# A change to a kernel

A Trainium2 kernel in raw Bass. Each change is traced through the code before it is run; then its result is given, and at the end why.

## The inputs

From the reference program:

~~~python
D_MODEL = 1024
BATCH = 1
SEQ = 2048
DEPTH = 1
DEC_BATCH = 8
DEC_SEQ = 16
PAST_LEN = 1024
CHUNK = 64
D_MIX = D_MODEL
D_A = D_MIX // 2
A_GROUPS = 4
A_GROUP_DIM = D_A // A_GROUPS
GMLP_CHUNK = 128
D_B = D_MIX - D_A
B_HEADS = 8
B_HEAD_DIM = D_B // B_HEADS
CONV_WIDTH = 4
LRU_C = 8.0
N_GROUPS = 4
EXPERTS_PER_GROUP = 8
N_EXPERTS = N_GROUPS * EXPERTS_PER_GROUP
TOP_K_INNER = 2
D_EXPERT = D_MODEL // 2
MOE_BLOCK = 128
EPS = 1e-6
kernel_name = "hymba_gmlp_rglru_hier_moe_stream_step"
~~~

The reference program's inputs, by name, type and shape:

~~~text
x_prompt: float32 [1, 2048, 1024]
x_sample: float32 [8, 16, 1024]
state_conv: float32 [1, 8, 3, 512]
state_rglru: float32 [1, 8, 512]
norm1_g: float32 [1, 1024]
w_in: float32 [1, 1024, 2048]
gmlp_ln_g: float32 [1, 512]
gmlp_ln_b: float32 [1, 512]
gmlp_w_s: float32 [1, 4, 128, 128]
gmlp_b_s: float32 [1, 4, 128]
conv_w: float32 [1, 4, 512]
conv_b: float32 [1, 512]
lru_w_a: float32 [1, 8, 64, 64]
lru_b_a: float32 [1, 8, 64]
lru_w_x: float32 [1, 8, 64, 64]
lru_b_x: float32 [1, 8, 64]
lru_lambda: float32 [1, 512]
w_out: float32 [1, 1024, 1024]
norm2_g: float32 [1, 1024]
router_group_w: float32 [1, 1024, 4]
router_group_b: float32 [1, 4]
router_expert_w: float32 [1, 1024, 32]
router_expert_b: float32 [1, 32]
expert_w_gate: float32 [1, 32, 1024, 512]
expert_w_up: float32 [1, 32, 1024, 512]
expert_w_down: float32 [1, 32, 512, 1024]
final_norm_g: float32 [1024]
~~~

## The kernel

This version passes the check below. Parts that the changes do not touch are left out, as marked.

~~~python
from contextlib import ExitStack
import concourse.bass as bass
from concourse import mybir
ALU = mybir.AluOpType
ACT = mybir.ActivationFunctionType
AX = mybir.AxisListType
F32 = mybir.dt.float32
U32 = mybir.dt.uint32
I32 = mybir.dt.int32
BF16 = mybir.dt.bfloat16
P = 128
D = 1024
KD = D // P
DA = 512
NC = DA // P
GT = 2
G = GT * P
SEQ = 2048
NPG = SEQ // G
STREAMS, FRAMES = 8, 16
NTOK = SEQ + STREAMS * FRAMES
NTILE = NTOK // P
TAPS = 4
NG, EPG = 4, 8
NE = NG * EPG
DE = 512
KE = DE // P
SIZES = (180, 156, 140, 132, 128)
CH = SIZES[0]
HF = CH // 2
CPE = -(-NTOK // CH)
SLOTS = CPE * CH
TMIN = 66
NW = NE + 1
EPS = 1e-6
GELU_C = 0.7978845608028654
BANKS = 8
BANK = 512
N_PAD = 96
RG = 4
# ... lines 41 to 51 left out
    def bank(self, seg, job):
        return self.where[seg, job][0]
    def before(self, seg, it, job):
        b, u = self.where[seg, job]
        return it * self.per[seg][b] + (self.first[seg][b] + u)
# ... lines 57 to 66 left out
PAIRS = range(KD // 2)
JOBS = PsumJobs([
# ... lines 69 to 79 left out
def squares(g, what, t):
    if what == "in":
        if isinstance(g, int) and g == 0:
            return t
        return (g - 1) * 2 * GT + GT + t
    if isinstance(g, int) and g >= NPG - 1:
        return (NPG - 1) * 2 * GT + GT + 1 + (g - NPG + 1) * GT + t
    return g * 2 * GT + 2 * GT + t
def hymba_step(nc, a):
    with ExitStack() as ctx:
        def sb(name, shape, dt=F32):
            return ctx.enter_context(nc.sbuf_tensor(name, shape, dt))
        def sem(name):
            return ctx.enter_context(nc.semaphore(name))
        acc = nc.dram_tensor("acc_rows", [NTOK, D], F32).ap()
        h2_rows = nc.dram_tensor("h2_rows", [NTOK, D], F32).ap()
        table = nc.dram_tensor("slot_table", [NE * SLOTS + CH, 2], U32).ap()
# ... lines 97 to 101 left out
        xa, xr = rows_m[:, 0], rows_m[:, 1]
# ... lines 103 to 105 left out
        h2 = catT.rearrange("p k n -> p (k n)").rearrange("p (t d) -> p t d", t=GT)
# ... lines 107 to 114 left out
        g1b = sb("g1b", [P, D])
        g2b = sb("g2b", [P, D])
# ... lines 117 to 122 left out
        rw = sb("rw", [P, KD, NG + NE])
        rb = sb("rb", [P, NG + NE])
        ident = sb("ident", [P, P])
        before = sb("before", [P, P], BF16)
# ... lines 127 to 136 left out
        mhalf = sb("mhalf", [P, NC])
        pad = sb("pad", [P, N_PAD])
        ssq = sb("ssq", [P, RG])
        rstd = sb("rstd", [P, RG])
# ... lines 141 to 177 left out
        idx_out = sb("idx_out", [HF, 2, 2], U32)
        idx_nx = sb("idx_nx", [HF, 2, 2], U32)
        idx_y = sb("idx_y", [HF, 2, 2], U32)
# ... lines 181 to 187 left out
        part = gate_m[0:HF, 0:2].rearrange("p a b c -> p (a b c)").rearrange("p (h d) -> p h d", h=2)
        yfin = gate_m[0:HF, 2:4].rearrange("p a b c -> p (a b c)").rearrange("p (h d) -> p h d", h=2)
# ... lines 190 to 198 left out
        ysb = w_out[0:HF, o:o + 2 * D].rearrange("p (h d) -> p h d", h=2)
        o += 2 * D
        junk = w_out[0:HF, o:o + D]
        tinit = aT.rearrange("p a b -> p (a b)")[:, 0:2 * CH].bitcast(U32).rearrange("p (n t) -> p n t", t=2)
        ps = [ctx.enter_context(nc.psum_tensor(f"ps{b}", [P, BANK], F32)) for b in range(BANKS)]
# ... lines 204 to 236 left out
        h2_ready = [sem(f"h2_ready{t}") for t in range(GT)]
# ... lines 238 to 251 left out
        plan_ready = sem("plan_ready")
        w_loaded = [[sem(f"w_loaded{i}{x}") for x in ("gu", "d")] for i in range(2)]
        ix_loaded = sem("ix_loaded")
        xg_loaded = sem("xg_loaded")
        sg_ready = sem("sg_ready")
        nx_loaded = sem("nx_loaded")
        io_ready = sem("io_ready")
        part_loaded = sem("part_loaded")
        part_stored = sem("part_stored")
        iy_ready = sem("iy_ready")
        ysq_ready = sem("ysq_ready")
        yms_ready = sem("yms_ready")
        yrs_ready = sem("yrs_ready")
        yfin_ready = sem("yfin_ready")
        y_stored = sem("y_stored")
        moe_carry = sem("moe_carry")
        fg_loaded = sem("fg_loaded")
        def wait(eng, s, value):
            if not (isinstance(value, int) and value <= 0):
                eng.wait_ge(s, value)
        def wait_full(eng, seg, it, job):
            eng.wait_ge(psum_full[JOBS.bank(seg, job)], JOBS.before(seg, it, job) + 1)
            return ps[JOBS.bank(seg, job)]
        def wait_free(eng, seg, it, job):
            wait(eng, psum_read[JOBS.bank(seg, job)], JOBS.before(seg, it, job))
            return ps[JOBS.bank(seg, job)]
        def wait_out(eng, seg, it, job):
            eng.wait_ge(psum_read[JOBS.bank(seg, job)], JOBS.before(seg, it, job) + 1)
        def full(seg, job):
            return psum_full[JOBS.bank(seg, job)]
        def read(seg, job):
            return psum_read[JOBS.bank(seg, job)]
        pads = iter(range(N_PAD))
        def carry(eng):
            n = next(pads)
            return eng.tensor_tensor(pad[:, n:n + 1], mhalf[:, 0:1], mhalf[:, 0:1], ALU.mult)
        N_CONST = 12
        def size_ends(eng):
            return [0] + [eng.value_load(plan[0:1, 2 * P + k:2 * P + k + 1], min_val=2 * k + 2, max_val=P - 2)
                          for k in range(len(SIZES))]
        def pair(bank, size):
            return bank[:, 0:2 * CH].rearrange("p (k n) -> p k n", n=CH)[:, :, 0:size]
        block = ctx.enter_context(nc.Block())
        @block.sync
        def _(sp):
            def load_x(g, t, dst, s):
                sp.dma_start(dst[:, t], a["x"].rearrange("(n p) d -> n p d", p=P)[bass.ds(g * GT + t, 1)]
                             .rearrange("a p d -> p (a d)")).then_inc(s[t], 16)
            for t in range(GT):
                load_x(0, t, xa, xa_loaded)
            sp.dma_start(g1b[:], a["norm1_g"].broadcast_to([P, D])).then_inc(g1_loaded, 16)
            early = [
                (cw[:], a["conv_w"]), (cb[:], a["conv_b"]), (lam[:], a["lam"]),
# ... lines 305 to 307 left out
            for dst, src in early:
                sp.dma_start(dst, src).then_inc(conv_loaded, 16)
            win = a["w_in"].rearrange("(k p) n -> p k n", p=P)
            def load_w(lo):
                sp.dma_start(w_in_v[:, :, lo:lo + DA], win[:, :, lo:lo + DA]).then_inc(w1_loaded[lo // DA], 16)
# ... lines 313 to 320 left out
            small = [
                (lngb[:], a["ln_g"].broadcast_to([P, DA])), (lnbb[:], a["ln_b"].broadcast_to([P, DA])),
                (bsb[:], a["b_s"].rearrange("a (g t) -> a g t", g=NC).broadcast_to([P, NC, P])),
                (wsT[:], a["w_sT"].rearrange("g s t -> s g t")),
                (g2b[:], a["norm2_g"].broadcast_to([P, D])),
                (rb[:], a["router_b"].broadcast_to([P, NG + NE])),
                (rw[:, :, 0:NG], a["router_gw"].rearrange("(p k) n -> p k n", p=P)),
                (rw[:, :, NG:NG + NE], a["router_ew"].rearrange("(p k) n -> p k n", p=P)),
            ]
            for dst, src in small:
                sp.dma_start(dst, src).then_inc(const_dma, 16)
            load_w(3 * DA)
            for s in range(STREAMS):
                r = slice(FRAMES * s, FRAMES * (s + 1))
# ... lines 335 to 344 left out
            for q in range(4):
                sp.dma_start(tv[q], tinit[0:NE * CPE // 4].rearrange("p n t -> p (n t)")).then_inc(table_ready, 16)
            sp.dma_start(table[NE * SLOTS:].rearrange("(a n) c -> a (n c)", a=1),
                         tinit[0:1].rearrange("p n t -> p (n t)")).then_inc(table_ready, 16)
            sp.dma_start(w_out_v, a["w_out"].rearrange("(k p) n -> p k n", p=P)).then_inc(const_w2, 16)
            def rows(dst, g, t):
                n = g * GT + t
                return dst[0:NTOK].rearrange("(n p) d -> n p d", p=P)[bass.ds(n, 1)].rearrange("a p d -> p (a d)")
            def group(seg, it, g, nxt, tiles):
                for t in range(nxt):
                    if t == 0:
                        wait_full(sp, seg, it, "xT3")
                    load_x(g + 2, t, xa, xa_loaded)
                for t in range(tiles):
                    wait_out(sp, seg, it, f"o{t}1")
                    sp.dma_start(rows(acc, g, t), xr[:, t]).then_inc(acc_stored[t], 16)
                for t in range(tiles):
                    sp.wait_ge(h2_ready[t], g + 1)
                    sp.dma_start(rows(h2_rows, g, t), h2[:, t]).then_inc(h2_stored[t], 16)
            def next_xr(seg, it, g, tiles):
                for t in range(tiles):
                    sp.wait_ge(h2_stored[t], 16 * g)
                    sp.wait_ge(acc_stored[t], 16 * g)
                    load_x(g, t, xr, xr_loaded)
# ... lines 369 to 385 left out
                sp.dma_start(a["conv_s"][:, c], xbs[:, c, :, FRAMES:FRAMES + TAPS - 1]).then_inc(state_out, 16)
            sp.wait_ge(h_ready, NPG + 1)
            sp.dma_start(a["h_s"], h0s[:]).then_inc(state_out, 16)
            wait_full(sp, "last", 0, "u1")
            def gate_up(e, i):
                for dst, src in ((wg_e[i], a["w_gate"]), (wu_e[i], a["w_up"])):
                    sp.dma_start(dst.rearrange("p k f -> p (k f)"), src.rearrange("e (p k) f -> e p (k f)", p=P)[bass.ds(e, 1)]
                                 .rearrange("a p n -> p (a n)")).then_inc(w_loaded[i][0], 16)
            def down(e, i):
                sp.dma_start(wd_e[i], a["w_down"].rearrange("e (f p) d -> e p f d", p=P)[bass.ds(e, 1)]
                             .rearrange("a p f d -> p (a f) d")).then_inc(w_loaded[i][1], 16)
            gate_up(0, 0)
            down(0, 0)
            group("last", 0, NPG, 0, 1)
            sp.wait_ge(xn_ready, GT * NPG + 1)
            sp.dma_start(g1b[:], a["final_g"].broadcast_to([P, D])).then_inc(fg_loaded, 16)
            sp.wait_ge(acc_stored[0], 16 * (NPG + 1))
            sp.wait_ge(h2_stored[0], 16 * (NPG + 1))
            wait_out(sp, "plan", 0, "plan")
            chunks = sp.value_load(plan[0:1, 2 * P + len(SIZES) - 1:2 * P + len(SIZES)], min_val=2 * len(SIZES), max_val=P - 2)
            def expert(q):
                return sp.value_load(plan[0:1, bass.ds(q, 1)], min_val=0, max_val=NE - 1)
# ... lines 408 to 410 left out
            with sp.Fori(2, chunks, 2) as q:
                for i in range(2):
                    e = expert(q + i)
                    wait_full(sp, "chunk", q + i - 2, f"gu{KE - 1}")
                    gate_up(e, i)
                    wait_full(sp, "chunk", q + i - 2, f"y{KD // 2 - 1}")
                    down(e, i)
            sp.wait_ge(state_out, 16 * (NC + 4))
# ... lines 419 to 423 left out
        def _(pool):
            def made(ins, s=const_pool):
                ins.then_inc(s, 1)
            pool.nop().then_inc(pay_free, 1)
            nc.gpsimd.memset(ident[:], 0.0).then_inc(pool_link, 1)
            nc.gpsimd.memset(before[:], 1.0).then_inc(pool_link, 1)
            nc.gpsimd.memset(mhalf[:], -0.5).then_inc(pool_link, 1)
            nc.gpsimd.memset(each[:], 1.0).then_inc(pool_link, 1)
            pool.wait_ge(pool_link, 4)
            made(nc.gpsimd.affine_select(out=ident[:], in_=ident[:], compare_op=ALU.not_equal, fill=1.0, base=0,
# ... lines 434 to 463 left out
            def scatter(n, t):
                pool.wait_ge(slot_ready, n + 1)
                carry(pool)
                for k in range(2):
                    pool.indirect_dma_start(table, bass.IndirectOffsetOnAxis(ap=slot[:, t, k:k + 1], axis=0),
                                            pay[:, t, k, :], None).then_inc(scattered, 16)
            def group(g, tiles, prev, ahead):
                for t in range(tiles):
                    pool.wait_ge(var_ready, g * GT + t + 1)
                    carry(pool)
                    nc.gpsimd.tensor_scalar(vrs[:, t], vmv[:, t, :, 1], EPS, None, ALU.add).then_inc(vrs_link, 1)
                    pool.wait_ge(vrs_link, g * GT + t + 1)
                    nc.gpsimd.tensor_tensor(vrs[:, t], vrs[:, t], mhalf[:], ALU.pow).then_inc(vrs_ready, 1)
                for t in range(ahead):
                    root(t, squares(g + 1, "in", t))
                for t in range(prev):
                    scatter((g - 1) * GT + t, t)
                for t in range(tiles):
                    root(GT + t, squares(g, "x1", t))
                if prev:
                    pool.wait_ge(scattered, 16 * 2 * GT * g)
                    pool.nop().then_inc(pay_free, 1)
# ... lines 486 to 492 left out
            pool.wait_ge(scattered, 16 * 2 * NTILE)
            def load_index_at(row, dst, s):
                pool.dma_start(dst[:], table[bass.ds(row, CH)].rearrange("(p h) c -> p h c", h=2)).then_inc(s, 16)
            def gather():
                for h in range(2):
                    pool.indirect_dma_start(xg[:, h, :], None, h2_rows,
                                            bass.IndirectOffsetOnAxis(ap=idx_in[:, h, 0:1], axis=0),
                                            bounds_check=NTOK - 1, oob_is_err=False).then_inc(xg_loaded, 16)
            load_index_at(0, idx_in, ix_loaded)
            load_index_at(0, idx_nx, nx_loaded)
# ... lines 503 to 509 left out
            chunks = pool.value_load(plan[0:1, 2 * P + len(SIZES) - 1:2 * P + len(SIZES)], min_val=2 * len(SIZES), max_val=P - 2)
            def load_index(q, dst, s):
                row = pool.value_load(plan[0:1, bass.ds(q + P, 1)], min_val=0, max_val=NE * SLOTS)
                load_index_at(row, dst, s)
            def carried(n):
                pool.wait_ge(moe_carry, n)
                carry(pool).then_inc(moe_carry, 1)
            pool.wait_ge(xg_loaded, 32)
            load_index(1, idx_in, ix_loaded)
            pool.wait_ge(ix_loaded, 32)
            wait_full(pool, "pre", 0, "xT3")
            gather()
            for h in range(2):
                pool.dma_start(idx_y[:, h, :], table[0:CH].rearrange("(p h) c -> p h c", h=2)[:, h, :]).then_inc(y_stored, 16)
            pool.nop().then_inc(yrs_ready, 1)
            pool.nop().then_inc(moe_carry, 1)
            with pool.Fori(0, chunks) as q:
                pool.wait_ge(nx_loaded, 16 * q + 16)
                carried(5 * q + 1)
                nc.gpsimd.tensor_copy(idx_out[:], idx_nx[:]).then_inc(io_ready, 1)
                pool.wait_ge(io_ready, q + 1)
                carried(5 * q + 2)
                for h in range(2):
                    pool.indirect_dma_start(part[:, h, :], None, acc,
                                            bass.IndirectOffsetOnAxis(ap=idx_out[:, h, 0:1], axis=0),
                                            bounds_check=NTOK - 1, oob_is_err=False).then_inc(part_loaded, 16)
                load_index(q + 1, idx_nx, nx_loaded)
                pool.wait_ge(xg_loaded, 32 * q + 64)
                load_index(q + 2, idx_in, ix_loaded)
                pool.wait_ge(ix_loaded, 16 * q + 48)
                wait_full(pool, "chunk", q, "xT3")
                carried(5 * q + 3)
                gather()
                for i in range(2):
                    for h in range(2):
                        wait_out(pool, "chunk", q, f"r{i}{h}")
                carried(5 * q + 4)
                for h in range(2):
                    pool.indirect_dma_start(acc, bass.IndirectOffsetOnAxis(ap=idx_out[:, h, 0:1], axis=0),
                                            ysb[:, h, :], None,
                                            bounds_check=NTOK - 1, oob_is_err=False).then_inc(part_stored, 16)
                pool.wait_ge(y_stored, 32 * q + 32)
                pool.wait_ge(ysq_ready, 2 * q + 3)
                carried(5 * q + 5)
                nc.gpsimd.tensor_copy(idx_y[:], idx_out[:]).then_inc(iy_ready, 1)
                nc.gpsimd.tensor_scalar(rstd[0:HF, 0:2], ssq[0:HF, 0:2], 1.0 / D, EPS, ALU.mult,
                                        ALU.add).then_inc(yms_ready, 1)
                pool.wait_ge(yms_ready, q + 1)
                nc.gpsimd.tensor_tensor(rstd[0:HF, 0:2], rstd[0:HF, 0:2], mhalf[0:HF, 0:2], ALU.pow).then_inc(yrs_ready, 1)
                pool.wait_ge(iy_ready, q + 1)
                pool.wait_ge(yfin_ready, 2 * q + 2)
                carried(5 * q + 6)
                for h in range(2):
                    pool.indirect_dma_start(a["y"], bass.IndirectOffsetOnAxis(ap=idx_y[:, h, 0:1], axis=0),
                                            yfin[:, h, :], None,
                                            bounds_check=NTOK - 1, oob_is_err=False).then_inc(y_stored, 16)
                pool.wait_ge(part_stored, 32 * q + 32)
            pool.wait_ge(xg_loaded, 32 * chunks + 64)
            pool.wait_ge(nx_loaded, 16 * chunks + 16)
            pool.wait_ge(y_stored, 32 * chunks + 32)
        @block.tensor
        def _(pe):
            def inputs(seg, it, tiles, have):
                n = tiles * P
                pe.wait_ge(xn_ready, have)
                for j in range(4):
                    bank = wait_free(pe, seg, it, f"xT{j}")
                    for kk in range(2):
                        for t in range(tiles):
                            mm = pe.transpose(bank[:, kk * n + t * P:kk * n + (t + 1) * P],
                                              xa[:, t, (2 * j + kk) * P:(2 * j + kk + 1) * P], ident[:])
                    mm.then_inc(full(seg, f"xT{j}"), 1)
            def group(seg, it, g, tiles, prev, ahead):
                n = tiles * P
# ... lines 584 to 591 left out
                def first_use(s, count):
                    if seg == "first":
                        pe.wait_ge(s, count)
# ... lines 595 to 660 left out
            def logits(seg, it, t):
                bank = wait_free(pe, seg, it, f"lg{t}")
                wait_out(pe, seg, it, f"h2T{t}b")
                for k in range(KD):
                    mm = pe.matmul(bank[:, 0:NG + NE], h2T[:, k, :], rw[:, k, :], start=(k == 0), stop=(k == KD - 1))
                mm.then_inc(full(seg, f"lg{t}"), 1)
            def count_places(seg, it, tiles, gp):
                bank = wait_free(pe, seg, it, "pf")
                n = tiles * NE
                pe.wait_ge(hot_ready, gp * GT + tiles)
                pe.matmul(bank[:, 0:n], before[:], picked[:, 0:tiles, :], start=True, stop=True)
                mm = pe.matmul(bank[:, n:2 * n], each[:], picked[:, 0:tiles, :], start=True, stop=True)
                mm.then_inc(full(seg, "pf"), 1)
# ... lines 674 to 704 left out
            def chunk(q, i, size):
                pe.wait_ge(w_loaded[i][0], 16 * (q - i) + 32)
                for f in range(KE):
                    bank = wait_free(pe, "chunk", q, f"gu{f}")
                    for m, w in enumerate((wg_e[i], wu_e[i])):
                        for k in range(KD):
                            mm = pe.matmul(bank[:, m * CH:m * CH + size], w[:, k, f * P:(f + 1) * P],
                                           xTm[:, k, :, 0:size // 2],
                                           start=(k == 0), stop=(k == KD - 1))
                    mm.then_inc(full("chunk", f"gu{f}"), 1)
                columns("chunk", q, q + 1, size)
                wait_out(pe, "chunk", q, f"gu{KE - 1}")
                pe.wait_ge(w_loaded[i][1], 8 * (q - i) + 16)
                for j in PAIRS:
                    bank = wait_free(pe, "chunk", q, f"y{j}")
                    for k in range(2):
                        d = (2 * j + k) * P
                        for f in range(KE):
                            mm = pe.matmul(bank[:, k * CH:k * CH + size], wd_e[i][:, f, d:d + P], hTm[:, f, 0:size],
                                           start=(f == 0), stop=(f == KE - 1))
                    mm.then_inc(full("chunk", f"y{j}"), 1)
                for i in range(2):
                    wait_out(pe, "chunk", q, f"y{1 + 2 * i}")
                    for h in range(2):
                        bank = wait_free(pe, "chunk", q, f"r{i}{h}")
                        for d in range(4):
                            at, n = h * (size // 2), max(size // 2, TMIN)
                            mm = pe.transpose(bank[0:n, d * P:(d + 1) * P], yT[:, 4 * i + d, at:at + n], ident[:])
                        mm.then_inc(full("chunk", f"r{i}{h}"), 1)
                wait_out(pe, "chunk", q, "xT3")
# ... lines 735 to 739 left out
        def _(act):
            def h2_columns(seg, it, t, gp, sq_n):
                act.wait_ge(sq_ready, sq_n)
                for i, half in enumerate("ab"):
                    bank = wait_full(act, seg, it, f"h2T{t}{half}")
                    nc.scalar.copy(h2T[:, 4 * i:4 * i + 4, :], bank[:, :].rearrange("p (k n) -> p k n", k=4))\
                        .then_inc(read(seg, f"h2T{t}{half}"), 1)
            def router_exp(t, gp):
                act.wait_ge(dv_ready, gp * GT + t + 1)
                nc.scalar.activation(dv[:, t, 0:NG + 1], dv[:, t, 0:NG + 1], ACT.Exp).then_inc(dve_exp, 1)
            def square(src, col, n):
                wait(act, sq_ready, n)
                nc.scalar.activation(h2T[:].rearrange("p a b -> p (a b)"), src, ACT.Square,
                                     accum_out=ssq[:, col:col + 1]).then_inc(sq_ready, 1)
            def input_columns(seg, it, tiles):
                n = tiles * P
                for j in range(4):
                    bank = wait_full(act, seg, it, f"xT{j}")
                    nc.scalar.copy(hT[:, 2 * j:2 * j + 2, 0:n], bank[:, 0:2 * n].rearrange("p (k n) -> p k n", k=2))\
                        .then_inc(read(seg, f"xT{j}"), 1)
            def group(seg, it, g, tiles, prev, ahead):
                n = tiles * P
                act.wait_ge(halo_ready, g + 1)
                for p in range(2):
                    if 0 < p <= prev:
                        h2_columns(seg, it, p - 1, g - 1, squares(g - 1, "x1", prev - 1) + 1)
                    bank = wait_full(act, seg, it, f"xb{p}")
                    if seg == "last":
                        for cc in range(2):
                            ins = nc.scalar.copy(xbs[:, 2 * p + cc, :, TAPS - 1:],
                                                 bank[:, cc * n:(cc + 1) * n].rearrange("p (s f) -> p s f", f=FRAMES))
                    else:
                        ins = nc.scalar.copy(xbT[:, 2 * p:2 * p + 2, TAPS - 1:],
                                             bank[:, 0:2 * n].rearrange("p (c n) -> p c n", c=2))
                    ins.then_inc(read(seg, f"xb{p}"), 1)
                if prev > 1:
                    h2_columns(seg, it, 1, g - 1, squares(g - 1, "x1", prev - 1) + 1)
                for c in range(NC):
                    bank = wait_full(act, seg, it, f"ga{c}")
                    for m in range(2):
                        ins = nc.scalar.activation(ri[:, m, c, 0:n], bank[:, m * n:(m + 1) * n], ACT.Sigmoid,
                                                   bias=nb[:, m, c:c + 1])
                    ins.then_inc(read(seg, f"ga{c}"), 1)
                for t in range(prev):
                    router_exp(t, g - 1)
                for t in range(ahead):
                    act.wait_ge(xa_loaded[t], 16 * g + 32)
                    square(xa[:, t], t, squares(g + 1, "in", t))
                if seg == "first":
                    act.wait_ge(table_ready, 16 * 5)
                    act.wait_ge(const_dve, 8)
                wait_out(act, seg, it, f"ga{NC - 1}")
                for c in range(NC):
                    nc.scalar.activation(aT[:, c, 0:n], ri[:, 0, c, 0:n], ACT.Exp, scale=nsp[:, c:c + 1])
                    nc.scalar.activation(ri[:, 0, c, 0:n], ri[:, 0, c, 0:n], ACT.Tanh, scale=nsp[:, c:c + 1])\
                        .then_inc(at_ready, 1)
                for p in range(2):
                    bank = wait_full(act, seg, it, f"gg{p}")
                    v = bank[:, 0:2 * n].rearrange("p (c n) -> p c n", c=2)
                    nc.scalar.copy(gS[:, 2 * p:2 * p + 2, 0:n], v)
                    nc.scalar.activation(gt[:, 2 * p:2 * p + 2, 0:n], v, ACT.Square)\
                        .then_inc(read(seg, f"gg{p}"), 1)
                act.wait_ge(gin_ready, g + 1)
                nc.scalar.activation(gt[:, :, 0:n], gt[:, :, 0:n], ACT.Tanh, scale=GELU_C).then_inc(gth_ready, 1)
                act.wait_ge(q_ready, g + 1)
                nc.scalar.activation(qT[:, :, 0:n], qT[:, :, 0:n], ACT.Sqrt, scale=-1.0).then_inc(gain_ready, 1)
                if ahead:
                    input_columns(seg, it, ahead)
                for t in range(tiles):
                    wait_out(act, seg, it, f"o{t}1")
                    square(xr[:, t], GT + t, squares(g, "x1", t))
# ... lines 811 to 829 left out
            def x_columns(seg, q, size):
                for j in PAIRS:
                    bank = wait_full(act, seg, q, f"xT{j}")
                    both = bank[:, 0:2 * CH].rearrange("p (x n) -> p x n", n=HF)[:, :, 0:size // 2]
                    nc.scalar.copy(xTm[:, 2 * j:2 * j + 2].rearrange("p k h n -> p (k h) n")[:, :, 0:size // 2], both)\
                        .then_inc(read(seg, f"xT{j}"), 1)
            def chunk(q, size):
                for f in range(KE):
                    bank = wait_full(act, "chunk", q, f"gu{f}")
                    nc.scalar.activation(sg[:, f, 0:size], bank[:, 0:size], ACT.Silu).then_inc(sg_ready, 1)
                x_columns("chunk", q, size)
                for h in range(2):
                    for i in range(2):
                        wait_out(act, "chunk", q, f"r{i}{h}")
                    act.wait_ge(ysq_ready, 2 * q + 1 + h)
                    act.wait_ge(yrs_ready, q + 1)
                    nc.scalar.activation(junk[0:size // 2], ysb[0:size // 2, h], ACT.Square,
                                         accum_out=ssq[0:size // 2, h:h + 1]).then_inc(ysq_ready, 1)
            act.nop().then_inc(ysq_ready, 1)
            x_columns("pre", 0, CH)
            wait_out(act, "plan", 0, "plan")
            ends = size_ends(act)
            for k, size in enumerate(SIZES):
                with act.Fori(ends[k], ends[k + 1]) as q:
                    chunk(q, size)
        @block.vector
        def _(dve):
            V = nc.vector
            def linked(s):
                state = [0, 0]
                def start(base):
                    state[0], state[1] = base, 0
                def link(ins):
                    state[1] += 1
                    ins.then_inc(s, 1)
                    dve.wait_ge(s, state[0] + state[1])
                return start, link, state
# ... lines 867 to 870 left out
            def input_rows(g, tiles):
                for t in range(tiles):
                    dve.wait_ge(rs_ready, squares(g, "in", t) + 1)
                    V.scalar_tensor_tensor(out=xa[:, t], in0=xa[:, t], scalar=rstd[:, t:t + 1], in1=g1b[:],
                                           op0=ALU.mult, op1=ALU.mult).then_inc(xn_ready, 1)
# ... lines 876 to 885 left out
            dve.wait_ge(conv_loaded, 16 * 6)
            dve.wait_ge(act_link, 4)
            V.tensor_tensor(lamt[:, 0], lamt[:, 0], lamt[:, 2], ALU.add).then_inc(const_dve, 1)
            dve.wait_ge(const_dve, 7)
            V.tensor_scalar(nsp[:], lamt[:, 0], -8.0, None, ALU.mult).then_inc(const_dve, 1)
            MAIN, CHOOSE, ASSIGN = 22, 13, 9
            def by_k(x, spread):
                return x.rearrange("p (m k) -> p k m", k=KD) if spread else x.rearrange("p (k m) -> p k m", k=KD)
            def group(seg, it, g, tiles, prev, ahead):
                n = tiles * P
                start_m(g * MAIN)
                for c in range(NC):
                    if c % 2 == 0:
                        wait_out(dve, seg, it, f"xb{c // 2}")
# ... lines 900 to 918 left out
                for t in range(tiles):
# ... lines 920 to 928 left out
                    for c in range(NC):
                        ins = V.tensor_scalar(vn[:, t, c * P:(c + 1) * P], bank[:, c * P:(c + 1) * P],
                                              vmv[:, t, c, 0:1], vrs[:, t, c:c + 1], ALU.subtract, ALU.mult)
                    ins.then_inc(read(seg, f"v{t}"), 1)
                    if t == 0 and prev > 1:
                        choose(seg, it, 1, g - 1)
# ... lines 935 to 987 left out
                for p in range(2):
                    bank = wait_full(dve, seg, it, f"u{p}")
                    V.tensor_tensor(catT[:, 2 * p:2 * p + 2, 0:n], bank[:, 0:2 * n].rearrange("p (c n) -> p c n", c=2),
                                    sS[:, 2 * p:2 * p + 2, 0:n], ALU.mult).then_inc(read(seg, f"u{p}"), 1)
                if prev:
                    assign(seg, it, prev, g - 1)
                for t in range(tiles):
                    dve.wait_ge(xr_loaded[t], 16 * g + 16)
                    for h in range(2):
                        bank = wait_full(dve, seg, it, f"o{t}{h}")
                        x = xr[:, t, h * BANK:(h + 1) * BANK]
                        V.tensor_tensor(x, bank[:, :], x, ALU.add).then_inc(read(seg, f"o{t}{h}"), 1)
                for t in range(tiles):
                    dve.wait_ge(rs_ready, squares(g, "x1", t) + 1)
                    V.scalar_tensor_tensor(out=by_k(h2[:, t], 0), in0=by_k(xr[:, t], 1), scalar=rstd[:, GT + t:GT + t + 1],
                                           in1=by_k(g2b[:], 1), op0=ALU.mult, op1=ALU.mult).then_inc(h2_ready[t], 1)
                if seg == "first":
                    assert main[1] == MAIN, main[1]
            def choose(seg, it, t, gp):
                start_c((gp * GT + t) * CHOOSE)
                bank = wait_full(dve, seg, it, f"lg{t}")
                V.tensor_tensor(gl[:, t, 0:NG], bank[:, 0:NG], rb[:, 0:NG], ALU.add)
                V.tensor_tensor(el[:, t], bank[:, NG:NG + NE], rb[:, NG:], ALU.add).then_inc(read(seg, f"lg{t}"), 1)
                wait_out(dve, seg, it, f"lg{t}")
                carry(dve)
                clink(V.max(m8[:, t, 0], gl[:, t]))
                carry(dve)
                clink(V.max_index(i8[:, t, 0], m8[:, t, 0], gl[:, t]))
                clink(V.tensor_copy(rf[:, t, 0:1], i8[:, t, 0, 0:1]))
                clink(V.tensor_scalar(mk[:, t], iota32[:, 0:NG], rf[:, t, 0:1], None, ALU.is_equal))
                clink(V.tensor_scalar(ein[:, t], el[:, t, 0:EPG], mk[:, t, 0:1], None, ALU.mult))
                for j in range(1, NG):
                    clink(V.scalar_tensor_tensor(out=ein[:, t], in0=el[:, t, j * EPG:(j + 1) * EPG],
                                                 scalar=mk[:, t, j:j + 1], in1=ein[:, t], op0=ALU.mult, op1=ALU.add))
                carry(dve)
                clink(V.max(m8[:, t, 1], ein[:, t]))
                carry(dve)
                clink(V.max_index(i8[:, t, 1], m8[:, t, 1], ein[:, t]))
                V.tensor_scalar(rf[:, t, 3:4], rf[:, t, 0:1], float(EPG), None, ALU.mult)
                clink(V.tensor_copy(rf[:, t, 1:3], i8[:, t, 1, 0:2]))
                clink(V.tensor_scalar(rf[:, t, 1:3], rf[:, t, 1:3], rf[:, t, 3:4], None, ALU.add))
                V.tensor_scalar(hot[:, t, 0], iota32[:, 0:NE], rf[:, t, 1:2], None, ALU.is_equal)
                clink(V.tensor_scalar(hot[:, t, 1], iota32[:, 0:NE], rf[:, t, 2:3], None, ALU.is_equal))
                V.tensor_tensor(picked[:, t], hot[:, t, 0], hot[:, t, 1], ALU.add).then_inc(hot_ready, 1)
                V.tensor_scalar(dv[:, t, 0:NG], gl[:, t, 0:NG], m8[:, t, 0, 0:1], None, ALU.subtract)
                V.tensor_tensor(dv[:, t, NG:NG + 1], m8[:, t, 1, 1:2], m8[:, t, 1, 0:1], ALU.subtract).then_inc(dv_ready, 1)
                assert choose_n[1] == CHOOSE, choose_n[1]
            def take_places(seg, it, tiles):
                bank = wait_full(dve, seg, it, "pf")
                V.tensor_copy(places[:, 0:64 * tiles], bank[:, 0:64 * tiles]).then_inc(read(seg, "pf"), 1)
            def assign(seg, it, tiles, gp):
                bank = places
# ... lines 1040 to 1119 left out
            V.tensor_scalar(diag[:, 0], ident[:], pq[:, 0:1], None, ALU.mult)
            V.tensor_scalar(diag[:, 1], ident[:], pq[:, 1:2], None, ALU.mult).then_inc(diag_ready, 1)
            bank = wait_full(dve, "plan", 0, "plan")
            V.tensor_copy(plan[0:1, 2 * P:2 * P + len(SIZES)], pairs[0:1]).then_inc(plan_ready, 1)
            dve.wait_ge(plan_ready, 1)
            V.tensor_copy(plan[0:1, 0:2 * P], bank[0:1, 0:2 * P]).then_inc(read("plan", "plan"), 1)
            wait_out(dve, "plan", 0, "plan")
            ends = size_ends(dve)
            def chunk(q, size):
                for f in range(KE):
                    bank = ps[JOBS.bank("chunk", f"gu{f}")]
                    dve.wait_ge(sg_ready, KE * q + f + 1)
                    V.tensor_tensor(hTm[:, f, 0:size], bank[:, CH:CH + size], sg[:, f, 0:size], ALU.mult)\
                        .then_inc(read("chunk", f"gu{f}"), 1)
                for j in PAIRS:
                    bank = wait_full(dve, "chunk", q, f"y{j}")
                    V.tensor_copy(yT[:, 2 * j:2 * j + 2, 0:size], pair(bank, size)).then_inc(read("chunk", f"y{j}"), 1)
                dve.wait_ge(io_ready, q + 1)
                dve.wait_ge(part_loaded, 32 * q + 32)
                for i in range(2):
                    for h in range(2):
                        bank = wait_full(dve, "chunk", q, f"r{i}{h}")
                        V.scalar_tensor_tensor(out=ysb[0:size // 2, h, i * BANK:(i + 1) * BANK], in0=bank[0:size // 2, :],
                                                     scalar=idx_out[0:size // 2, h, 1:2].bitcast(F32),
                                                     in1=part[0:size // 2, h, i * BANK:(i + 1) * BANK], op0=ALU.mult, op1=ALU.add)\
                            .then_inc(read("chunk", f"r{i}{h}"), 1)
                dve.wait_ge(yrs_ready, q + 2)
                dve.wait_ge(y_stored, 32 * q + 32)
                for h in range(2):
                    V.scalar_tensor_tensor(out=yfin[0:size // 2, h], in0=ysb[0:size // 2, h], scalar=rstd[0:size // 2, h:h + 1],
                                           in1=g1b[0:size // 2], op0=ALU.mult, op1=ALU.mult).then_inc(yfin_ready, 1)
            dve.wait_ge(fg_loaded, 16)
            for k, size in enumerate(SIZES):
                with dve.Fori(ends[k], ends[k + 1]) as q:
                    chunk(q, size)
def kernel(**inputs):
    import numpy as np
    import concourse.bacc as bacc
    from concourse.bass_utils import run_bass_kernel_spmd
    x = {n: np.ascontiguousarray(v) for n, v in inputs.items()}
    cols = lambda v: np.ascontiguousarray(v.reshape(-1, NC, P).transpose(2, 1, 0))
    arrays = {
        "x": np.concatenate([x["x_prompt"].reshape(SEQ, D), x["x_sample"].reshape(-1, D)]),
        "conv_state": cols(x["state_conv"][0].reshape(-1, DA)).reshape(P, NC, STREAMS, TAPS - 1),
        "h0": cols(x["state_rglru"][0]),
        "norm1_g": x["norm1_g"], "w_in": x["w_in"][0], "ln_g": x["gmlp_ln_g"], "ln_b": x["gmlp_ln_b"],
        "w_sT": np.ascontiguousarray(x["gmlp_w_s"][0].transpose(0, 2, 1)),
        "b_s": x["gmlp_b_s"][0].reshape(1, NC * P),
        "conv_w": cols(x["conv_w"][0]), "conv_b": cols(x["conv_b"])[:, :, 0].copy(),
        "lru_w": np.stack([x["lru_w_a"][0], x["lru_w_x"][0]]),
        "gate_b": np.stack([cols(x[n].reshape(1, DA))[:, :, 0] for n in ("lru_b_a", "lru_b_x")], axis=1),
        "lam": cols(x["lru_lambda"])[:, :, 0].copy(),
        "w_out": x["w_out"][0], "norm2_g": x["norm2_g"],
        "router_gw": x["router_group_w"][0], "router_ew": x["router_expert_w"][0],
        "router_b": np.concatenate([x["router_group_b"], x["router_expert_b"]], axis=1),
        "w_gate": x["expert_w_gate"][0], "w_up": x["expert_w_up"][0], "w_down": x["expert_w_down"][0],
        "final_g": x["final_norm_g"].reshape(1, D),
    }
    outs = {"y": (NTOK, D), "conv_p": (P, NC, TAPS - 1), "h_p": (P, NC), "v_s": (STREAMS * FRAMES, DA),
            "conv_s": (P, NC, STREAMS, TAPS - 1), "h_s": (P, NC, STREAMS)}
    nc = bacc.Bacc("TRN2", target_bir_lowering=False, num_devices=1)
    aps = {n: nc.dram_tensor(f"in_{n}", v.shape, F32, kind="ExternalInput").ap() for n, v in arrays.items()}
    aps |= {n: nc.dram_tensor(f"out_{n}", v, F32, kind="ExternalOutput").ap() for n, v in outs.items()}
    hymba_step(nc, aps)
    r = run_bass_kernel_spmd(nc, [{f"in_{n}": v for n, v in arrays.items()}], core_ids=[0]).results[0]
    y = r["out_y"]
    rows = lambda v: np.moveaxis(v, (1, 0), (-2, -1)).reshape(*v.shape[2:], DA)
    return (y[:SEQ].reshape(1, SEQ, D), y[SEQ:].reshape(STREAMS, FRAMES, D),
            rows(r["out_conv_p"]).reshape(1, 1, TAPS - 1, DA), rows(r["out_h_p"]).reshape(1, 1, DA),
            r["out_v_s"].reshape(1, STREAMS, FRAMES, DA), rows(r["out_conv_s"]).reshape(1, STREAMS, TAPS - 1, DA),
            rows(r["out_h_s"]).reshape(1, STREAMS, DA))
~~~

## The check

Each version is built for the chip and then run in the instruction-level simulator with its race detector on. The run must end, and the outputs must be finite and agree with the reference within bounds. A version can fail by a data race, a semaphore race, a deadlock, NaN or inf, wrong values, a read of memory that it has not written, or a refusal by the build. The simulator fills memory that was never written with NaN and refuses most reads of bytes that still belong to an earlier tile.

## Change 1, to the kernel above

~~~diff
--- before.py
+++ after.py
@@ -255,9 +255,11 @@
         xg_loaded = sem("xg_loaded")
         sg_ready = sem("sg_ready")
         nx_loaded = sem("nx_loaded")
+        none_loaded = sem("none_loaded")
         io_ready = sem("io_ready")
         part_loaded = sem("part_loaded")
         part_stored = sem("part_stored")
+        added = sem("added")
         iy_ready = sem("iy_ready")
         ysq_ready = sem("ysq_ready")
         yms_ready = sem("yms_ready")
@@ -324,8 +326,8 @@
                 (wsT[:], a["w_sT"].rearrange("g s t -> s g t")),
                 (g2b[:], a["norm2_g"].broadcast_to([P, D])),
                 (rb[:], a["router_b"].broadcast_to([P, NG + NE])),
-                (rw[:, :, 0:NG], a["router_gw"].rearrange("(p k) n -> p k n", p=P)),
-                (rw[:, :, NG:NG + NE], a["router_ew"].rearrange("(p k) n -> p k n", p=P)),
+                (rw[:, :, 0:NG], a["router_gw"].rearrange("(k p) n -> p k n", p=P)),
+                (rw[:, :, NG:NG + NE], a["router_ew"].rearrange("(k p) n -> p k n", p=P)),
             ]
             for dst, src in small:
                 sp.dma_start(dst, src).then_inc(const_dma, 16)
@@ -389,8 +391,8 @@
             wait_full(sp, "last", 0, "u1")
             def gate_up(e, i):
                 for dst, src in ((wg_e[i], a["w_gate"]), (wu_e[i], a["w_up"])):
-                    sp.dma_start(dst.rearrange("p k f -> p (k f)"), src.rearrange("e (p k) f -> e p (k f)", p=P)[bass.ds(e, 1)]
-                                 .rearrange("a p n -> p (a n)")).then_inc(w_loaded[i][0], 16)
+                    sp.dma_start(dst, src.rearrange("e (k p) f -> e p k f", p=P)[bass.ds(e, 1)]
+                                 .rearrange("a p k f -> p (a k) f")).then_inc(w_loaded[i][0], 16)
             def down(e, i):
                 sp.dma_start(wd_e[i], a["w_down"].rearrange("e (f p) d -> e p f d", p=P)[bass.ds(e, 1)]
                              .rearrange("a p f d -> p (a f) d")).then_inc(w_loaded[i][1], 16)
@@ -521,52 +523,63 @@
             gather()
             for h in range(2):
                 pool.dma_start(idx_y[:, h, :], table[0:CH].rearrange("(p h) c -> p h c", h=2)[:, h, :]).then_inc(y_stored, 16)
+            load_index_at(NE * SLOTS, idx_out, none_loaded)
             pool.nop().then_inc(yrs_ready, 1)
             pool.nop().then_inc(moe_carry, 1)
-            with pool.Fori(0, chunks) as q:
-                pool.wait_ge(nx_loaded, 16 * q + 16)
-                carried(5 * q + 1)
-                nc.gpsimd.tensor_copy(idx_out[:], idx_nx[:]).then_inc(io_ready, 1)
-                pool.wait_ge(io_ready, q + 1)
-                carried(5 * q + 2)
+            def fetch_rows():
                 for h in range(2):
                     pool.indirect_dma_start(part[:, h, :], None, acc,
                                             bass.IndirectOffsetOnAxis(ap=idx_out[:, h, 0:1], axis=0),
                                             bounds_check=NTOK - 1, oob_is_err=False).then_inc(part_loaded, 16)
+            def roots(n):
+                pool.wait_ge(y_stored, 32 * n + 32)
+                pool.wait_ge(ysq_ready, 2 * n + 3)
+                carried(6 * n + 2)
+                nc.gpsimd.tensor_copy(idx_y[:], idx_out[:]).then_inc(iy_ready, 1)
+                nc.gpsimd.tensor_scalar(rstd[0:HF, 0:2], ssq[0:HF, 0:2], 1.0 / D, EPS, ALU.mult,
+                                        ALU.add).then_inc(yms_ready, 1)
+                pool.wait_ge(yms_ready, n + 1)
+                nc.gpsimd.tensor_tensor(rstd[0:HF, 0:2], rstd[0:HF, 0:2], mhalf[0:HF, 0:2], ALU.pow).then_inc(yrs_ready, 1)
+            def store_rows(n, c):
+                pool.wait_ge(yfin_ready, 2 * n + 2)
+                carried(c)
+                for h in range(2):
+                    pool.indirect_dma_start(a["y"], bass.IndirectOffsetOnAxis(ap=idx_y[:, h, 0:1], axis=0),
+                                            yfin[:, h, :], None,
+                                            bounds_check=NTOK - 1, oob_is_err=False).then_inc(y_stored, 16)
+            pool.wait_ge(none_loaded, 16)
+            fetch_rows()
+            with pool.Fori(0, chunks) as q:
+                pool.wait_ge(added, 2 * q + 2)
+                carried(6 * q + 1)
+                for h in range(2):
+                    pool.indirect_dma_start(acc, bass.IndirectOffsetOnAxis(ap=idx_out[:, h, 0:1], axis=0),
+                                            ysb[:, h, :], None,
+                                            bounds_check=NTOK - 1, oob_is_err=False).then_inc(part_stored, 16)
+                roots(q)
+                pool.wait_ge(nx_loaded, 16 * q + 16)
+                pool.wait_ge(iy_ready, q + 1)
+                pool.wait_ge(part_stored, 32 * q + 32)
+                carried(6 * q + 3)
+                nc.gpsimd.tensor_copy(idx_out[:], idx_nx[:]).then_inc(io_ready, 1)
+                pool.wait_ge(io_ready, q + 1)
+                carried(6 * q + 4)
+                fetch_rows()
                 load_index(q + 1, idx_nx, nx_loaded)
+                store_rows(q, 6 * q + 5)
                 pool.wait_ge(xg_loaded, 32 * q + 64)
                 load_index(q + 2, idx_in, ix_loaded)
                 pool.wait_ge(ix_loaded, 16 * q + 48)
                 wait_full(pool, "chunk", q, "xT3")
-                carried(5 * q + 3)
+                carried(6 * q + 6)
                 gather()
-                for i in range(2):
-                    for h in range(2):
-                        wait_out(pool, "chunk", q, f"r{i}{h}")
-                carried(5 * q + 4)
-                for h in range(2):
-                    pool.indirect_dma_start(acc, bass.IndirectOffsetOnAxis(ap=idx_out[:, h, 0:1], axis=0),
-                                            ysb[:, h, :], None,
-                                            bounds_check=NTOK - 1, oob_is_err=False).then_inc(part_stored, 16)
-                pool.wait_ge(y_stored, 32 * q + 32)
-                pool.wait_ge(ysq_ready, 2 * q + 3)
-                carried(5 * q + 5)
-                nc.gpsimd.tensor_copy(idx_y[:], idx_out[:]).then_inc(iy_ready, 1)
-                nc.gpsimd.tensor_scalar(rstd[0:HF, 0:2], ssq[0:HF, 0:2], 1.0 / D, EPS, ALU.mult,
-                                        ALU.add).then_inc(yms_ready, 1)
-                pool.wait_ge(yms_ready, q + 1)
-                nc.gpsimd.tensor_tensor(rstd[0:HF, 0:2], rstd[0:HF, 0:2], mhalf[0:HF, 0:2], ALU.pow).then_inc(yrs_ready, 1)
-                pool.wait_ge(iy_ready, q + 1)
-                pool.wait_ge(yfin_ready, 2 * q + 2)
-                carried(5 * q + 6)
-                for h in range(2):
-                    pool.indirect_dma_start(a["y"], bass.IndirectOffsetOnAxis(ap=idx_y[:, h, 0:1], axis=0),
-                                            yfin[:, h, :], None,
-                                            bounds_check=NTOK - 1, oob_is_err=False).then_inc(y_stored, 16)
-                pool.wait_ge(part_stored, 32 * q + 32)
+            roots(chunks)
+            pool.wait_ge(iy_ready, chunks + 1)
+            store_rows(chunks, 6 * chunks + 3)
             pool.wait_ge(xg_loaded, 32 * chunks + 64)
             pool.wait_ge(nx_loaded, 16 * chunks + 16)
-            pool.wait_ge(y_stored, 32 * chunks + 32)
+            pool.wait_ge(part_stored, 32 * chunks)
+            pool.wait_ge(y_stored, 32 * chunks + 64)
         @block.tensor
         def _(pe):
             def inputs(seg, it, tiles, have):
@@ -833,18 +846,25 @@
                     both = bank[:, 0:2 * CH].rearrange("p (x n) -> p x n", n=HF)[:, :, 0:size // 2]
                     nc.scalar.copy(xTm[:, 2 * j:2 * j + 2].rearrange("p k h n -> p (k h) n")[:, :, 0:size // 2], both)\
                         .then_inc(read(seg, f"xT{j}"), 1)
+            def row_squares(n):
+                for h in range(2):
+                    act.wait_ge(added, 2 * n + 1 + h)
+                    act.wait_ge(ysq_ready, 2 * n + 1 + h)
+                    act.wait_ge(yrs_ready, n + 1)
+                    nc.scalar.activation(junk, ysb[:, h], ACT.Square, accum_out=ssq[0:HF, h:h + 1]).then_inc(ysq_ready, 1)
             def chunk(q, size):
                 for f in range(KE):
                     bank = wait_full(act, "chunk", q, f"gu{f}")
                     nc.scalar.activation(sg[:, f, 0:size], bank[:, 0:size], ACT.Silu).then_inc(sg_ready, 1)
+                    if f == 1:
+                        row_squares(q)
                 x_columns("chunk", q, size)
-                for h in range(2):
-                    for i in range(2):
-                        wait_out(act, "chunk", q, f"r{i}{h}")
-                    act.wait_ge(ysq_ready, 2 * q + 1 + h)
-                    act.wait_ge(yrs_ready, q + 1)
-                    nc.scalar.activation(junk[0:size // 2], ysb[0:size // 2, h], ACT.Square,
-                                         accum_out=ssq[0:size // 2, h:h + 1]).then_inc(ysq_ready, 1)
+                act.wait_ge(part_stored, 32 * q + 32)
+                act.wait_ge(yfin_ready, 2 * q + 2)
+                for i in range(2):
+                    bank = wait_full(act, "chunk", q, f"r{i}0")
+                    nc.scalar.copy(ysb[0:size // 2, 0, i * BANK:(i + 1) * BANK], bank[0:size // 2, :])\
+                        .then_inc(read("chunk", f"r{i}0"), 1)
             act.nop().then_inc(ysq_ready, 1)
             x_columns("pre", 0, CH)
             wait_out(act, "plan", 0, "plan")
@@ -852,6 +872,7 @@
             for k, size in enumerate(SIZES):
                 with act.Fori(ends[k], ends[k + 1]) as q:
                     chunk(q, size)
+            row_squares(ends[-1])
         @block.vector
         def _(dve):
             V = nc.vector
@@ -889,8 +910,6 @@
             dve.wait_ge(const_dve, 7)
             V.tensor_scalar(nsp[:], lamt[:, 0], -8.0, None, ALU.mult).then_inc(const_dve, 1)
             MAIN, CHOOSE, ASSIGN = 22, 13, 9
-            def by_k(x, spread):
-                return x.rearrange("p (m k) -> p k m", k=KD) if spread else x.rearrange("p (k m) -> p k m", k=KD)
             def group(seg, it, g, tiles, prev, ahead):
                 n = tiles * P
                 start_m(g * MAIN)
@@ -999,8 +1018,8 @@
                         V.tensor_tensor(x, bank[:, :], x, ALU.add).then_inc(read(seg, f"o{t}{h}"), 1)
                 for t in range(tiles):
                     dve.wait_ge(rs_ready, squares(g, "x1", t) + 1)
-                    V.scalar_tensor_tensor(out=by_k(h2[:, t], 0), in0=by_k(xr[:, t], 1), scalar=rstd[:, GT + t:GT + t + 1],
-                                           in1=by_k(g2b[:], 1), op0=ALU.mult, op1=ALU.mult).then_inc(h2_ready[t], 1)
+                    V.scalar_tensor_tensor(out=h2[:, t], in0=xr[:, t], scalar=rstd[:, GT + t:GT + t + 1], in1=g2b[:],
+                                           op0=ALU.mult, op1=ALU.mult).then_inc(h2_ready[t], 1)
                 if seg == "first":
                     assert main[1] == MAIN, main[1]
             def choose(seg, it, t, gp):
@@ -1125,33 +1144,44 @@
             V.tensor_copy(plan[0:1, 0:2 * P], bank[0:1, 0:2 * P]).then_inc(read("plan", "plan"), 1)
             wait_out(dve, "plan", 0, "plan")
             ends = size_ends(dve)
+            def add_rows(n):
+                dve.wait_ge(part_loaded, 32 * n + 32)
+                for h in range(2):
+                    for i in range(2):
+                        wait(dve, read("chunk", f"r{i}{h}"), JOBS.before("chunk", n, f"xT{2 * i + h}"))
+                    V.scalar_tensor_tensor(out=ysb[:, h], in0=ysb[:, h], scalar=idx_out[:, h, 1:2].bitcast(F32),
+                                           in1=part[:, h], op0=ALU.mult, op1=ALU.add).then_inc(added, 1)
+            def norm_rows(n):
+                dve.wait_ge(yrs_ready, n + 2)
+                dve.wait_ge(y_stored, 32 * n + 32)
+                for h in range(2):
+                    V.scalar_tensor_tensor(out=yfin[:, h], in0=ysb[:, h], scalar=rstd[0:HF, h:h + 1],
+                                           in1=g1b[0:HF], op0=ALU.mult, op1=ALU.mult).then_inc(yfin_ready, 1)
             def chunk(q, size):
                 for f in range(KE):
                     bank = ps[JOBS.bank("chunk", f"gu{f}")]
                     dve.wait_ge(sg_ready, KE * q + f + 1)
                     V.tensor_tensor(hTm[:, f, 0:size], bank[:, CH:CH + size], sg[:, f, 0:size], ALU.mult)\
                         .then_inc(read("chunk", f"gu{f}"), 1)
+                    if f == 0:
+                        add_rows(q)
+                    if f == 2:
+                        norm_rows(q)
                 for j in PAIRS:
                     bank = wait_full(dve, "chunk", q, f"y{j}")
                     V.tensor_copy(yT[:, 2 * j:2 * j + 2, 0:size], pair(bank, size)).then_inc(read("chunk", f"y{j}"), 1)
-                dve.wait_ge(io_ready, q + 1)
-                dve.wait_ge(part_loaded, 32 * q + 32)
+                dve.wait_ge(part_stored, 32 * q + 32)
+                dve.wait_ge(ysq_ready, 2 * q + 3)
                 for i in range(2):
-                    for h in range(2):
-                        bank = wait_full(dve, "chunk", q, f"r{i}{h}")
-                        V.scalar_tensor_tensor(out=ysb[0:size // 2, h, i * BANK:(i + 1) * BANK], in0=bank[0:size // 2, :],
-                                                     scalar=idx_out[0:size // 2, h, 1:2].bitcast(F32),
-                                                     in1=part[0:size // 2, h, i * BANK:(i + 1) * BANK], op0=ALU.mult, op1=ALU.add)\
-                            .then_inc(read("chunk", f"r{i}{h}"), 1)
-                dve.wait_ge(yrs_ready, q + 2)
-                dve.wait_ge(y_stored, 32 * q + 32)
-                for h in range(2):
-                    V.scalar_tensor_tensor(out=yfin[0:size // 2, h], in0=ysb[0:size // 2, h], scalar=rstd[0:size // 2, h:h + 1],
-                                           in1=g1b[0:size // 2], op0=ALU.mult, op1=ALU.mult).then_inc(yfin_ready, 1)
+                    bank = wait_full(dve, "chunk", q, f"r{i}1")
+                    V.tensor_copy(ysb[0:size // 2, 1, i * BANK:(i + 1) * BANK], bank[0:size // 2, :])\
+                        .then_inc(read("chunk", f"r{i}1"), 1)
             dve.wait_ge(fg_loaded, 16)
             for k, size in enumerate(SIZES):
                 with dve.Fori(ends[k], ends[k + 1]) as q:
                     chunk(q, size)
+            add_rows(ends[-1])
+            norm_rows(ends[-1])
 def kernel(**inputs):
     import numpy as np
     import concourse.bacc as bacc
~~~

### Trace

1. Hunks in order.
- New semaphores `none_loaded` and `added`.
- `rw` loads and `gate_up`: row order `(p k)` becomes `(k p)`.
- Pool: `idx_out` is pre-loaded from row `NE * SLOTS`. The loop is rebuilt from `fetch_rows`, `roots` and `store_rows`, with `carried` numbers of stride 6, a tail for n = `chunks`, and new final waits.
- ACT: `row_squares(n)` runs after `gu1`. `r00` and `r10` are copied into `ysb[:, 0]`. There is a tail call.
- DVE: `by_k` is gone and `h2` is unpermuted. `add_rows` runs after f = 0 and `norm_rows` after f = 2. `r01` and `r11` are copied into `ysb[:, 1]`. There are two tail calls.

2. Does the weight order still match the activations? Before, `by_k` made h2 column k*128+m hold feature m*8+k, and `(p k)` put row p*8+k at partition p, slot k. Now h2 column k*128+m holds feature k*128+m, and `(k p)` puts row k*128+p there. Both `rw` loads, `w_gate` and `w_up` change together. The `gate_up` destination is [128, 8, 512] and its source `p (a k) f` has the same shape. `w_down` reads `hTm`, which is untouched. The body of `columns` is left out, but contiguous 128-column blocks are what the old pairing required. This closes.

3. Is the first `idx_out` defined? `load_index_at(NE * SLOTS, idx_out, none_loaded)` reads CH rows, and the table has `NE * SLOTS + CH`. SP fills that end from `tinit[0:1]`, and `pool.wait_ge(none_loaded, 16)` precedes `fetch_rows`. DVE reads `idx_out` only after `part_loaded >= 32`, which the gathers post after that wait. How `tinit` is filled is left out. An out-of-range index is skipped by `bounds_check=NTOK - 1` with `oob_is_err=False`.

4. What does `add_rows(0)` read in `ysb` and `part`? `ysb` lies in `w_out`, which `sp.dma_start(w_out_v, ...)` loaded and which PE finished with before the `o` banks filled. `part` lies in `gate_m`. The values are stale, but those rows belong to the padding entry, so they should not reach an output.

5. DVE's wait before `add_rows(n)` is on the `r{i}{h}` bank, with the count before `xT{2 * i + h}`. Are these the same bank? `assign` and the job list are partly left out. If xT0..3 and r00, r01, r10, r11 take the same four banks in turn, the count is all reads before chunk n's xT, the r reads of chunk n-1 included. At n = 0 it is the count of all reads of that bank before the first chunk. The printed lines cannot settle the mapping.

6. Reuse of `ysb`. ACT overwrites half 0 after `part_stored >= 32q+32` (the acc scatter landed) and `yfin_ready >= 2q+2` (`norm_rows` done). Its own squares came earlier, and DVE's norm waited on their result through `yrs_ready`. DVE overwrites half 1 after `part_stored >= 32q+32` and `ysq_ready >= 2q+3`. Initial nop 1 plus 2(q+1) squares gives exactly 2q+3. These close. Per the Trainium skill's DMA page, the full count is what shows that a DMA's data landed, and full multiples of 32 are awaited.

7. Counts inside the loop, q = 0.
- `added >= 2` comes from `add_rows(0)`.
- `roots(0)` needs `y_stored >= 32` (the two `idx_y` loads) and `ysq_ready >= 3`.
- `yrs_ready` then reaches 2, which is what `norm_rows(0)` asks.
- Pool copies `idx_nx` after `iy_ready >= 1` and `part_stored >= 32`. It fetches, taking `part_loaded` to 64, which is what `add_rows(1)` asks.
- `store_rows(0)` needs `yfin_ready >= 2`.

For q = 1 each value advances by one trip. Could ACT's wait in `row_squares` block DVE? DVE's `add_rows` sits after f = 0, which needs only `sg_ready >= 4q+1`, posted before `row_squares`. `norm_rows` sits after f = 2, and ACT posts that sigmoid product after `row_squares`. No cycle is found here.

8. `acc` ordering: the gather for the next chunk follows `pool.wait_ge(part_stored, 32 * q + 32)`, so the scatter has landed. `part` and `idx_out` are rewritten after `added >= 2q+2`, so DVE has finished with them. `rstd` is rewritten in `roots(q)` after `store_rows(q-1)` saw `yfin_ready >= 2q`. These close.

9. `moe_carry`. The definition is `pool.wait_ge(moe_carry, n)` followed by `carry(pool).then_inc(moe_carry, 1)`, so each call adds one after waiting for n. Its start is `pool.nop().then_inc(moe_carry, 1)`, which gives 1. Trip 0 calls `carried` with 1, 2 (in `roots`), 3, 4, 5 (in `store_rows`) and 6. The values before each call are 1, 2, 3, 4, 5 and 6, and 7 after. Trip 1 begins with `carried(7)` at value 7 and ends at 13. With c = `chunks`, the value after the last trip is 6c+1.

10. Does the tail agree? `roots(chunks)` first waits `y_stored >= 32c+32`: 32 from the loads plus 32c is met. It then waits `ysq_ready >= 2c+3`: ACT's `row_squares(ends[-1])` brings 1+2c+2, met. Next is `carried(6 * n + 2)` with n = c, that is `wait_ge(moe_carry, 6c+2)`. The value is 6c+1. Inside the loop, `carried(6 * q + 1)` before the acc scatter makes the missing increment, but the tail has no scatter and no such call. For c = 10 the wait is for 62 at value 61.

11. Can another increment supply it? The only printed increments of `moe_carry` are the nop and the carry inside `carried`, both on Pool. Pool is itself stopped at this wait, and the only later increments are behind it. The old code does not disprove the count: it made six calls per trip with numbers 5q+1 to 5q+6, so its numbers lagged the value from the second trip on, which lets every wait through. The new stride of 6 is exact within the loop, and one too high after it.

12. Who else stops? DVE's `norm_rows(ends[-1])` waits `yrs_ready >= c+2`, while the nop and c calls give c+1. That increment is in `roots(chunks)`, behind Pool's wait. The final `y_stored` wait is never reached, and the last chunk's rows are not written.

13. Weighing: the loop body closes in steps 6 to 8. The bank pairing of step 5 rests on left-out lines. The tail wait of step 10 fails on every schedule and for any chunk count, since no reachable increment remains. The forecast is that the run stops in the tail with Pool waiting on `moe_carry` and DVE on `yrs_ready`: a deadlock.

Verdict before the run: it deadlocks (chance of passing: 4 in 100).

### Result

The version deadlocked.

~~~text
DeadlockException: Deadlock detected!
simulate(): machine quiescent with 8 timeline(s) still parked — deadlock:
  Core 0: PL waits for an instruction of its own.
  The program has branches, so an instruction said to be still to come may never run.
  Core 0: PL is stuck at I-763 (TensorTensor, kernel.py:289): moe_carry (Sem190) is 193 and must be >= 194. PL I-763 (TensorTensor, kernel.py:289) would add 1, but PL is stuck at it; 1 more instruction would add to it.
  Core 0: ACT is stuck at I-6135 (EventSemaphore, just after kernel.py:854): barrier_Pool_Activation_PE_DVE_SP_release (Sem97) is 0 and must be >= 1. PL I-6144 (EventSemaphore) would add 4, but comes 18 instructions after I-763, where PL is stuck.
  Core 0: SP is stuck at I-6141 (EventSemaphore): barrier_Pool_Activation_PE_DVE_SP_release (Sem97) is 0 and must be >= 1. PL I-6144 (EventSemaphore) would add 4, but comes 18 instructions after I-763, where PL is stuck.
  Core 0: DVE is stuck at I-6126 (EventSemaphore, just before kernel.py:1158): yrs_ready (Sem187) is 33 and must be >= 34. PL I-769 (TensorTensor, kernel.py:542) would add 1, but comes 4 instructions after I-763, where PL is stuck.
  Core 0: PE is stuck at I-6137 (EventSemaphore): barrier_Pool_Activation_PE_DVE_SP_release (Sem97) is 0 and must be >= 1. PL I-6144 (EventSemaphore) would add 4, but comes 18 instructions after I-763, where PL is stuck.
~~~

## Trying a fix

Step 10 of the trace found this fault. Sem190, `moe_carry`, is 193 = 6*32+1, while `roots(chunks)` asks 194 = 6*32+2 at I-763. DVE's `yrs_ready`, 33 against 34, waits behind it. The tail's two `carried` numbers must each drop by one, which needs no extra carry or `pad` column.

~~~diff
--- before.py
+++ after.py
@@ -532,8 +532,8 @@
                                             bass.IndirectOffsetOnAxis(ap=idx_out[:, h, 0:1], axis=0),
                                             bounds_check=NTOK - 1, oob_is_err=False).then_inc(part_loaded, 16)
-            def roots(n):
+            def roots(n, c):
                 pool.wait_ge(y_stored, 32 * n + 32)
                 pool.wait_ge(ysq_ready, 2 * n + 3)
-                carried(6 * n + 2)
+                carried(c)
                 nc.gpsimd.tensor_copy(idx_y[:], idx_out[:]).then_inc(iy_ready, 1)
                 nc.gpsimd.tensor_scalar(rstd[0:HF, 0:2], ssq[0:HF, 0:2], 1.0 / D, EPS, ALU.mult,
@@ -557,5 +557,5 @@
                                             ysb[:, h, :], None,
                                             bounds_check=NTOK - 1, oob_is_err=False).then_inc(part_stored, 16)
-                roots(q)
+                roots(q, 6 * q + 2)
                 pool.wait_ge(nx_loaded, 16 * q + 16)
                 pool.wait_ge(iy_ready, q + 1)
@@ -574,7 +574,7 @@
                 carried(6 * q + 6)
                 gather()
-            roots(chunks)
+            roots(chunks, 6 * chunks + 1)
             pool.wait_ge(iy_ready, chunks + 1)
-            store_rows(chunks, 6 * chunks + 3)
+            store_rows(chunks, 6 * chunks + 2)
             pool.wait_ge(xg_loaded, 32 * chunks + 64)
             pool.wait_ge(nx_loaded, 16 * chunks + 16)
~~~

The loop keeps its numbers. In the tail `roots` finds 6c+1 and leaves 6c+2, which `store_rows` asks. `yrs_ready` then reaches c+2, `yfin_ready` 2c+2 and `y_stored` 32c+64, so the final waits are met. All trips of the loop already ran. The remaining risk is a wrong value or a race in the tail that the deadlock hid, or stale padding rows; the printed waits speak against both. Chance of passing: 85 in 100.

The patched version passed the check.

The patch cures the count: the tail now asks for values that Pool's own calls reach, the loop's numbers stay, and no overlap is given up. The run confirms this and the final waits in the simulator; the patched version was not run on a chip. "must each drop by one" is too strong: a `carried(6 * chunks + 1)` ahead of `roots(chunks)` would also serve, at the price of one `pad` column.

## Why change 1 failed

A wait for at least a count passes only if the increments ordered before it, or still able to run, reach that count. The code of `carried` gives the rule: each call adds one, and only after its own wait. Before the change no `carried` call stood after the loop, and the stride of 5 against six calls left the awaited numbers at or below the value.

A chip would hang as well (not run): by the code no reachable instruction adds to the semaphore, and the Trainium skill's page "Debugging Trainium Hangs" names unsatisfiable semaphore waits as a cause.

The trace in hindsight. The forecast of a deadlock was right, and steps 10 and 12 decided it.

One slip, without effect: step 7 says "ACT posts that sigmoid product", but the code posts `ACT.Silu`, and the product is DVE's `tensor_tensor`.

Step 5's bank pairing and step 4's account of old contents rested on left-out lines. The patched version passes with these lines unchanged, so neither does harm in the simulator, though the bank mapping itself stays unprinted. The passing outputs also bear out step 2's weight order.

To carry over. When loop code using numbered semaphore waits is moved into helpers that are also called after the loop, count the increments really made before each wait of the tail. If a call stays behind in the loop body and the tail keeps the loop's numbers, the semaphore is one short at the tail's first wait after the missing call.
